# A change to a kernel

A Trainium2 kernel in raw Bass. Each change is traced through the code before it is run; then its result is given, and at the end why.

## The inputs

From the reference program:

~~~python
D_MODEL = 1024
BATCH = 1
SEQ = 1024
DEPTH = 1
CHUNK = 64
PLE_DIM = 256
EPS = 1e-6
LRU_WIDTH = D_MODEL // 2
LRU_BLOCKS = 8
LRU_BLOCK = LRU_WIDTH // LRU_BLOCKS
CONV_WIDTH = 4
LRU_C = 8.0
N_Q_HEADS = 8
N_KV_HEADS = 2
HEAD_DIM = 64
Q_GROUP = N_Q_HEADS // N_KV_HEADS
WINDOW = 128
WINDOW_CHUNKS = WINDOW // CHUNK
ATTN_WIDTH = N_Q_HEADS * HEAD_DIM
KV_WIDTH = N_KV_HEADS * HEAD_DIM
MIX_WIDTH = LRU_WIDTH + ATTN_WIDTH
IN_WIDTH = 2 * LRU_WIDTH + ATTN_WIDTH + 2 * KV_WIDTH
D_FF = 4 * D_MODEL
NEG_INF = -1e30
kernel_name = "hymba_rglru_swa_sink_alibi_block"
_drawn_inputs = setup_inputs
def setup_inputs(seed: int = 0) -> dict:
    key = jax.random.key(seed)
    ks = jax.random.split(key, 24)
    f32 = jnp.float32
    def nrm(k, shape, scale):
        return jax.random.normal(k, shape, f32) * scale
    def gain(k, shape):
        return 1.0 + 0.05 * jax.random.normal(k, shape, f32)
    a0 = jax.random.uniform(ks[10], (DEPTH, LRU_WIDTH), f32, 0.9, 0.999)
    base = a0 ** (1.0 / LRU_C)
    lam = jnp.log(base) - jnp.log1p(-base)
    return {
        "x": nrm(ks[0], (BATCH, SEQ, D_MODEL), 1.0),
        "p": nrm(ks[1], (DEPTH, BATCH, SEQ, PLE_DIM), 1.0),
        "g_mix": gain(ks[2], (DEPTH, D_MODEL)),
        "w_in": nrm(ks[3], (DEPTH, D_MODEL, IN_WIDTH), D_MODEL ** -0.5),
        "w_conv": nrm(ks[4], (DEPTH, CONV_WIDTH, LRU_WIDTH), CONV_WIDTH ** -0.5),
        "b_conv": nrm(ks[5], (DEPTH, LRU_WIDTH), 0.02),
        "w_lru_a": nrm(ks[6], (DEPTH, LRU_BLOCKS, LRU_BLOCK, LRU_BLOCK), LRU_BLOCK ** -0.5),
        "b_lru_a": nrm(ks[7], (DEPTH, LRU_WIDTH), 0.02),
        "w_lru_i": nrm(ks[8], (DEPTH, LRU_BLOCKS, LRU_BLOCK, LRU_BLOCK), LRU_BLOCK ** -0.5),
        "b_lru_i": nrm(ks[9], (DEPTH, LRU_WIDTH), 0.02),
        "lru_lambda": lam,
        "sinks": nrm(ks[11], (DEPTH, N_Q_HEADS), 0.5),
        "g_lru_out": gain(ks[12], (DEPTH, LRU_WIDTH)),
        "g_attn_out": gain(ks[13], (DEPTH, ATTN_WIDTH)),
        "w_out": nrm(ks[14], (DEPTH, MIX_WIDTH, D_MODEL), MIX_WIDTH ** -0.5),
        "g_ffn": gain(ks[15], (DEPTH, D_MODEL)),
        "w_ff1": nrm(ks[16], (DEPTH, D_MODEL, D_FF), D_MODEL ** -0.5),
        "w_ff2": nrm(ks[17], (DEPTH, D_FF, D_MODEL), D_FF ** -0.5),
        "g_ple": gain(ks[18], (DEPTH, D_MODEL)),
        "w_ple_gate": nrm(ks[19], (DEPTH, D_MODEL, D_MODEL), D_MODEL ** -0.5),
        "w_ple_proj": nrm(ks[20], (DEPTH, PLE_DIM, D_MODEL), PLE_DIM ** -0.5),
        "g_final": gain(ks[21], (D_MODEL,)),
    }
def setup_inputs(seed=0):
    import zlib
    import numpy as np
    out = dict(_drawn_inputs(seed))
    spreads = {}
    factors = {'b_lru_a': 21.369, 'b_lru_i': 8.0, 'g_ple': 25.929}
    for name, (base, spread) in spreads.items():
        noise = np.random.default_rng([zlib.crc32(name.encode()), seed]).standard_normal(out[name].shape)
        drawn = base * np.exp(spread * noise) if base else spread * noise
        out[name] = __import__('jax').numpy.asarray(drawn.astype(out[name].dtype))
    for name, factor in factors.items():
        out[name] = (out[name] * factor).astype(out[name].dtype)
    return out
~~~

## The kernel

This version passes the check below. Parts that the changes do not touch are left out, as marked.

~~~python
from contextlib import ExitStack
import numpy as np
import concourse.bass as bass
from concourse import mybir
F32 = mybir.dt.float32
F32R = mybir.dt.float32r
ALU = mybir.AluOpType
ACT = mybir.ActivationFunctionType
AX = mybir.AxisListType
P = 128
SEQ = 1024
D = 1024
KD = D // P
HALF = SEQ // 2
# ... lines 15 to 37 left out
PARTS = ((0, HALF), (HALF, HALF // 2), (HALF + HALF // 2, HALF // 2))
LAST = len(PARTS) - 1
# ... lines 40 to 48 left out
OUT_BANKS = 3
A_BANKS = (1, 2, 0, 3)
FIRST_FF = (1, 2, 0, 3)
GATE_AT = [5, 9, 13, 17]
H_MIX, H_LRU, H_ATT, H_PLE = 0, 16, 24, 32
SS_MIX, SS_LRU, SS_ATT, SS_FFN, SS_PLE, SS_FIN = 0, 2, 4, 6, 8, 10
SQ_TILES = [8, 8, 4, 4, 4, 4, 8, 8, 8, 8] + [12, 4, 4]
SQ_BY = [sum(SQ_TILES[:n + 1]) for n in range(len(SQ_TILES))]
RING = 2
GATE_TOKENS = (PARTS[0], (HALF, HALF), PARTS[1], PARTS[2])
CELLS = [(m, t) for t in (0, 1) for m in range(4)] + [(m, 0) for m in range(4, KD)] + [
# ... lines 60 to 66 stand in the diff
for _name, _n in (("g_mix", KD), ("w_conv", 4 * LT), ("b_conv", LT), ("b_lru_a", LT), ("b_lru_i", LT),
                  ("lru_lambda", LT), ("g_lru_out", LT), ("g_attn_out", LT), ("g_ffn", KD), ("g_ple", KD),
                  ("g_final", KD), ("sinks", 8)):
    VEC[_name] = slice(sum(v.stop - v.start for v in VEC.values()), sum(v.stop - v.start for v in VEC.values()) + _n)
NVEC = sum(v.stop - v.start for v in VEC.values())
def build(nc, x, p, vectors, gates_w, w_in, w_out, w_ff1, w_ff2, w_ple_gate, w_ple_proj, alibi, out):
    ctx = ExitStack()
    with ctx:
        KB = 1024
        base = -(-(nc.sbuf_base) // 32) * 32
        def at(name, offset, shape, dt=F32):
            return nc.alloc_sbuf_tensor_at(name, shape, dt, offset=base + offset)
        def sem(name):
            return ctx.enter_context(nc.semaphore(name))
        XT, HH, HL, WH, WL, ST = 0, 32 * KB, 64 * KB, 96 * KB, 112 * KB, 128 * KB
        T, Y, G, Q = 144 * KB, 160 * KB, 176 * KB, 192 * KB
        KV = 208 * KB
        xT = at("xT", XT, [P, KD, SEQ])
# ... lines 85 to 135 left out
        r_fin = at("r_fin", KV, [P, SEQ])
        sq2 = at("sq2", Q + 4 * KB, [P, RING, HALF])
# ... lines 138 to 140 left out
        for name, shape in (("r_mix", [P, SEQ]), ("ident", [P, P]), ("ones", [P, P]), ("vec", [P, NVEC]),
# ... lines 142 to 146 left out
        r_mix, ident, ones, vec = (small[n] for n in ("r_mix", "ident", "ones", "vec"))
# ... lines 148 to 150 left out
        (v_mix, v_conv, v_bconv, v_ba, v_bi, v_lam, v_lru, v_att, v_ffn, v_ple, v_fin, sink) = (
            vec[:, VEC[n]] for n in VEC)
        c_tanh, c_exp = lam[:, 4, :], lam[:, 5, :]
        bank = [ctx.enter_context(nc.psum_tensor(f"bank{i}", [P, HALF], F32)) for i in range(8)]
# ... lines 155 to 159 left out
        first_w_in, first_x_in, last_done = sem("first_w_in"), sem("first_x_in"), sem("last_done")
        first_high, first_low = sem("first_high"), sem("first_low")
        out_ready = [sem(f"out_ready{k}") for k in range(KD)]
        out_done = [sem(f"out_done{pair}") for pair in range(KD // 2)]
        consts, w_split, sq_used, p_ready, pool_chain = (
            sem(n) for n in ("consts", "w_split", "sq_used", "p_ready", "pool_chain"))
# ... lines 166 to 168 left out
        w_high, h_high, sq_done, rms_done, lam_exp, gates_sig, lru_tanh, lru_exp, lru_root = (
            sem(n) for n in ("w_high", "h_high", "sq_done", "rms_done", "lam_exp", "gates_sig", "lru_tanh",
                             "lru_exp", "lru_root"))
        gelu_done, vt_read, exp_done, pt0_read, u_high, pp_high, gate_sig, x_scaled = (
            sem(n) for n in ("gelu_done", "vt_read", "exp_done", "pt0_read", "u_high", "pp_high", "gate_sig",
                             "x_scaled"))
        dve_chain, lam_abs, lam_ready, h_ready, main_free, conv_done, lru_m2, state_done = (
            sem(n) for n in ("dve_chain", "lam_abs", "lam_ready", "h_ready", "main_free", "conv_done", "lru_m2",
                             "state_done"))
        y_done, y_normed, s_read, max_done, den_done, pt1_read, o_read, pads_ready = (
            sem(n) for n in ("y_done", "y_normed", "s_read", "max_done", "den_done", "pt1_read", "o_read",
                             "pads_ready"))
        att_normed, ffn_normed, ffn_high, ffn_ready = (
            sem(n) for n in ("att_normed", "ffn_normed", "ffn_high", "ffn_ready"))
        w1_in, w1_high, w1_split, s_made, w2_in, w2_high, w2_split, prod_done = (
            sem(n) for n in ("w1_in", "w1_high", "w1_split", "s_made", "w2_in", "w2_high", "w2_split", "prod_done"))
        p1_read, p5_read, u2_made, u3_made, c22_made, c12_made, c11_read, c21_made = (
            sem(n) for n in ("p1_read", "p5_read", "u2_made", "u3_made", "c22_made", "c12_made", "c11_read",
                             "c21_made"))
        t_made, t_high, t_ready = ({i: sem(f"{n}{i}") for i in (1, 2, 3, 4)} for n in ("t_made", "t_high", "t_ready"))
        relu_done, u_sq, u_ready, y_added, pp_ready, gate_scaled, x_gated, fin_ready = (
            sem(n) for n in ("relu_done", "u_sq", "u_ready", "y_added", "pp_ready", "gate_scaled", "x_gated",
                             "fin_ready"))
        def half(hf):
            return slice(hf * HALF, (hf + 1) * HALF)
        def w1_quarter(ring, q):
            return ring[:, FF_FIRST % 2, :].rearrange("p (k m c) -> p k m c", k=KD, m=2)[
                :, LT * (q // 2):LT * (q // 2 + 1), q % 2, :]
        def left(i, w, c):
            return (w1_quarter(w, 0), c[:, 1], c[:, 0], w1_quarter(w, 1), c[:, 2], w1_quarter(w, 2),
                    w1_quarter(w, 3))[i]
        def right(i, h, t):
            return (h[:, 0:LT, half(1)], t[2], t[1], t[3], h[:, LT:KD, half(0)], h[:, LT:KD, half(1)], t[4])[i]
        def unit_tile(u):
            return ring_tile(sq, SQ_BY[SS_ATT - 1] + u)
        def raw_h(k, hf):
# ... lines 205 to 217 left out
        def main_bank(g):
            if g < L0:
                return bank[g % IN_BANKS], g - IN_BANKS if g >= IN_BANKS else None
            if g < A0:
                i = (g - L0) % OUT_BANKS
                if g - L0 < OUT_BANKS:
                    return bank[i], max(q for q in range(L0) if q % IN_BANKS == i)
                return bank[i], g - OUT_BANKS
            i = A_BANKS[(g - A0) % 4]
            if g - A0 < 4:
                return bank[i], max(q for q in range(L0, A0) if (q - L0) % OUT_BANKS == i) if i < OUT_BANKS else None
            return bank[i], g - 4
# ... lines 230 to 235 left out
                eng.wait_ge(main_done, A0 + 12 + 4 * (n - IN_PIECES - 2))
        def tokens(part):
            return slice(PARTS[part][0], sum(PARTS[part]))
        def span(n):
            return (half(n % 2), HALF) if n < SS_FIN else (tokens(n - SS_FIN), PARTS[n - SS_FIN][1])
        def ring_tile(ring, q):
            return ring[:, q % RING, :] if q < SQ_BY[SS_FIN] else ring[:, q % RING, 0:PARTS[LAST][1]]
        def result(k, part):
            return xT[:, k, tokens(part)]
        def cell(q):
# ... lines 246 to 251 stand in the diff
            q = SQ_BY[n] - SQ_TILES[n] + i
            if n >= 2 and i == 0:
                eng.wait_ge(ss_done, n - 1)
            eng.wait_ge(sq_done, q + 1)
            if q >= 1:
                eng.wait_ge(sq_used, q)
            dst, src = total[:, span(n)[0]], ring_tile(ring, q)
            if i == 0:
                eng.tensor_copy(dst, src).then_inc(sq_used, 1)
            else:
                eng.tensor_tensor(dst, dst, src, ALU.add).then_inc(sq_used, 1)
        block = ctx.enter_context(nc.Block())
        @block.sync
        def _(sp):
            def load_x(i):
                hf, k = i // 4, 2 * (i % 4)
                sp.dma_start(xT[:, k:k + 2, half(hf)], x.rearrange("(k p) t -> p k t", p=P)[:, k:k + 2, half(hf)]
                             ).then_inc(x_in[i], 16)
            def load_half(s, src):
                if s >= STAGES:
                    sp.wait_ge(w_split, s - STAGES + 1)
                sp.dma_start(stage[:, s % STAGES, :], src).then_inc(stage_in[s % STAGES], 16)
# ... lines 274 to 276 left out
            sp.dma_start(stage[:, 0, 0:QP], w_in[0, 0, :, 0:QP]).then_inc(first_w_in, 16)
            sp.dma_start(vec[:, :], vectors).then_inc(vec_in, 16)
            sp.dma_start(xT[:, 0, half(0)], x[0:P, half(0)]).then_inc(first_x_in, 16)
            sp.dma_start(stage[:, 0, QP:HP], w_in[0, 0, :, QP:HP]).then_inc(stage_in[0], 16)
            sp.dma_start(xT[:, 1, half(0)], x[P:2 * P, half(0)]).then_inc(x_in[0], 16)
# ... lines 282 to 286 left out
            for n in range(1, IN_PIECES):
                load_piece(n, w_in, n)
                if n == 1:
                    sp.dma_start(gate_w[:, :, :, :], gates_w).then_inc(gatew_in, 16)
            load_piece(IN_PIECES, w_out, 0)
            sp.wait_ge(y_normed, LT)
            sp.dma_start(bias[:, :], alibi).then_inc(bias_in, 16)
# ... lines 294 to 297 left out
            def load_w1(b):
                for h in range(2):
                    sp.dma_start(w_raw[:, FF_FIRST % 2, h * HP:(h + 1) * HP], w_ff1[b, h]).then_inc(w1_in, 16)
            def load_w2(b):
                sp.wait_ge(ff2_done, 16 * b)
                for h in range(2):
                    sp.dma_start(w_raw[:, (FF_FIRST + 1) % 2, h * HP:(h + 1) * HP], w_ff2[b, h]).then_inc(w2_in, 16)
            sp.wait_ge(ff1_done, 4)
            load_w1(1)
            load_w2(1)
            with sp.Fori(2, FF_BLOCKS) as b:
                sp.wait_ge(prod_done, PRODUCTS * b - PRODUCTS)
                load_w1(b)
                load_w2(b)
            sp.wait_ge(prod_done, PRODUCTS * (FF_BLOCKS - 2) + 3)
            sp.dma_start(pT[:, :, :], p.rearrange("(k q) t -> q k t", q=P)).then_inc(p_in, 16)
            for h in range(2):
                sp.dma_start(pw_raw[:, h * HP:(h + 1) * HP], w_ple_proj[0, h]).then_inc(pw_in, 16)
            sp.wait_ge(prod_done, PRODUCTS * (FF_BLOCKS - 2) + 5)
            for i in range(GATE_PIECES):
                load_piece(GATE_FIRST + i, w_ple_gate, i)
            out_tiles = out.rearrange("(k p) t -> p k t", p=P)
            for part in range(LAST):
                for pair in range(KD // 2):
                    k = 2 * pair
                    sp.wait_ge(out_ready[k], part + 1)
# ... lines 324 to 336 stand in the diff
            pool.memset(ones[:, :], 1.0).then_inc(consts, 1)
            pool.memset(eps[:, :], EPS).then_inc(consts, 1)
            pool.wait_ge(pool_chain, 1)
            pool.affine_select(out=ident[:, :], in_=ident[:, :], compare_op=ALU.not_equal, fill=1.0,
                               base=0, pattern=[[-1, P]], channel_multiplier=1).then_inc(consts, 1)
            def low(s):
                n = s // 2
                pool.wait_ge(w_high, s + 1)
                o = (s % 2) * HP
                lo, hi = w_lo[:, slot(n), o:o + HP], w_hi[:, slot(n), o:o + HP]
# ... lines 347 to 350 left out
            def probs(u):
                pool.wait_ge(den_done, u + 1)
                e = prob[:, u % 2, :].rearrange("p (b k) -> p b k", k=P)
                pool.tensor_tensor(e, e, den[:, u % 2, :].unsqueeze(2).to_broadcast([P, 8, P]),
                                   ALU.mult).then_inc(p_ready, 1)
# ... lines 356 to 409 left out
            def w2_low(b):
                for h in range(2):
                    o = slice(h * HP, (h + 1) * HP)
# ... lines 413 to 424 left out
            sums(SS_PLE, sq2, acc2)
# ... lines 426 to 428 left out
            low(2 * (GATE_FIRST + 1) + 1)
            sums(SS_PLE + 1, sq2, acc2)
            def final_add(q):
                m, t, tok, _ = cell(q)
                if m == 0:
                    pool.wait_ge(ss_done, SS_PLE + t + 1)
                pool.wait_ge(sq_done, SQ_BY[SS_FIN - 1] + q + 1)
                pool.wait_ge(sq_used, SQ_BY[SS_FIN - 1] + q)
                dst = acc2[:, tok]
                if m == 0:
# ... lines 439 to 446 stand in the diff
                pe.matmul(o, whi, hh, start=first, stop=False, skip_group_check=onto)
                pe.matmul(o, whi, hl, start=False, stop=False, skip_group_check=onto)
                return pe.matmul(o, wlo, hh, start=False, stop=last, skip_group_check=onto)
            def group(g, n, kt, m, hf, k_h, h_first, ready, middle=None):
                cols = PIECE // kt
                o, before = main_bank(g)
                o = o[:, :]
                if before is not None:
                    pe.wait_ge(main_free, before + 1)
                for k in range(kt):
# ... lines 457 to 469 left out
            def first_groups(hf):
                g = 2 * hf
                for k in range(KD):
# ... lines 473 to 477 left out
                    for m in range(2):
                        c = k * 256 + m * P
                        last = passes(bank[g + m][:, :], w_hi[:, 0, c:c + P], w_lo[:, 0, c:c + P],
# ... lines 481 to 483 left out
            def sum_rows(n, total, b):
                pe.wait_ge(sq_used, SQ_BY[n])
                if n >= 1:
                    pe.wait_ge(rms_done, n)
                tok, width = span(n)
                pe.matmul(bank[b][:, 0:width], ones[:, :], total[:, tok], start=True, stop=True
                          ).then_inc(ss_done, 1)
            def gates(j):
                pe.wait_ge(gw_split, 1)
                for hf in range(2):
                    pe.wait_ge(gx_low, 2 * j + hf + 1)
                    for i in range(2):
# ... lines 496 to 500 left out
                        passes(bank[b][:, :], gw_hi[:, i, j, :], gw_lo[:, i, j, :], gx_hi[:, half(hf)],
                               gx_lo[:, half(hf)], True, True).then_inc(gates_done, 1)
            def turn_v(i):
# ... lines 504 to 509 left out
                for c in range(4 * i, 4 * i + 4):
                    last = pe.transpose(bank[6 + i % 2][:, (c % 4) * P:(c % 4 + 1) * P],
                                        vT[:, c * CHUNK:c * CHUNK + P], ident[:, :])
                last.then_inc(vt_done, 1)
            def scores(u):
# ... lines 515 to 519 left out
                for cp in range(2):
                    c = 2 * u + cp
                    for a in range(2):
                        for g in range(NKV):
                            r = slice(g * HD, (g + 1) * HD)
                            last = pe.matmul(bank[4 + g][:, (2 * cp + a) * P:(2 * cp + a + 1) * P],
# ... lines 526 to 529 left out
            def turn_p(u):
                pe.wait_ge(p_ready, u + 1)
                for g in range(NKV):
# ... lines 533 to 536 left out
                    for i in range(4):
                        last = pe.transpose(bank[6 + g][:, i * P:(i + 1) * P],
                                            prob[:, u % 2, (4 * g + i) * P:(4 * g + i + 1) * P], ident[:, :])
                    last.then_inc(pt_done, 1)
            def values(u):
# ... lines 542 to 547 left out
                for cp in range(2):
                    v, c = v_win(2 * u + cp)
                    for g in range(NKV):
                        last = pe.matmul(bank[3][g * HD:(g + 1) * HD, cp * 256:(cp + 1) * 256],
# ... lines 552 to 597 left out
            def product(b, i):
                o = bank[(0, 1, 3, 2, 3, 0, 2)[i]][:, :]
# ... lines 600 to 612 left out
            def ff2(b):
                for hf in range(2):
                    pe.wait_ge(u_ready, 4 * b + (2 * hf + 2 + RING_FREE))
                    for m in range(KD):
                        q = KD * hf + m
                        o = bank[4 + q % 4][:, :]
                        pe.wait_ge(y_added, 16 * b + (q + 1))
# ... lines 620 to 624 left out
            pe.sem_inc(relu_done, 4)
            pe.sem_inc(y_added, 4)
            pe.wait_ge(rms_done, SS_ATT + 2)
            pe.wait_ge(w_split, 2 * (FF_FIRST + 1))
            for hf in range(2):
                for m in range(2):
                    pe.wait_ge(relu_done, 2 * hf + m + 1)
                pe.wait_ge(main_free, A0 + (14, 16)[hf])
                for k, m in [(k, m) for k in range(KD) for m in range(2)]:
# ... lines 634 to 636 left out
                    last = passes(bank[FIRST_FF[2 * hf + m]][:, :], w_hi[:, n1, c:c + P], w_lo[:, n1, c:c + P],
# ... lines 638 to 645 left out
            pe.wait_ge(relu_done, 4 + 4)
# ... lines 647 to 663 left out
            def gate(q, middle=None):
                m, t, tok, width = cell(q)
                n = GATE_FIRST + m // 2
                if q >= 4:
                    pe.wait_ge(gate_scaled, q - 3)
                elif q < 2:
                    pe.wait_ge(pp_kept, 4 + q + 1)
                o = bank[GATE_BANKS[q % 4]][:, 0:width]
# ... lines 672 to 682 left out
            def project(j, m, tok, width):
                if j == 0:
                    pe.wait_ge(pw_ready, 2)
                if j in (0, KD):
                    pe.wait_ge(pp_ready, 2 + 2 * (j // KD))
                if j < KD:
                    o = bank[j % 4]
                    if j >= 4:
                        pe.wait_ge(pp_kept, j - 3)
                else:
                    o = bank[2 + j % 2]
                    if j < KD + 2:
                        pe.wait_ge(pp_kept, j - 1)
                    else:
                        pe.wait_ge(x_gated, 2 * CELLS.index(LATE_CELLS[j - KD - 2]) + 1)
                for k in range(2):
                    c = k * D + m * P
                    last = passes(o[:, 0:width], pw_hi[:, c:c + P], pw_lo[:, c:c + P],
# ... lines 701 to 704 left out
            pe.wait_ge(y_added, 4 + 16 * FF_BLOCKS)
            sum_rows(SS_PLE, acc2, 4)
            for q in range(0, len(CELLS), 2):
                gate(q)
                gate(q + 1, (lambda: sum_rows(SS_FIN + 1, acc2, 4)) if q == 16 else None)
                for i in (q, q + 1):
                    m, t, tok, width = cell(i)
                    if t > 0:
                        project(KD + LATE_CELLS.index(CELLS[i]), m, tok, width)
                if q == 2:
                    sum_rows(SS_PLE + 1, acc2, 4)
                if q == 12:
# ... lines 717 to 725 stand in the diff
        @block.scalar
        def _(act):
            def high(s):
                n = s // 2
                act.wait_ge(stage_in[s % STAGES], stage_count(s))
                o = (s % 2) * HP
                hi = w_hi[:, slot(n), o:o + HP]
                act.activation(hi, stage[:, s % STAGES, :], ACT.Copy).then_inc(w_high, 1)
            def stage_count(s):
                return 16 * (s // STAGES + 1)
            def split_high(i, src, scale, k, hf):
# ... lines 737 to 739 left out
                if scale is None:
                    act.activation(dst, src, ACT.Copy).then_inc(h_high, 1)
                else:
                    act.activation(dst, src, ACT.Copy, scale=scale).then_inc(h_high, 1)
            def square(q, ring, src):
                if q >= RING:
                    act.wait_ge(sq_used, q - RING + 1)
                act.activation(ring_tile(ring, q), src, ACT.Square).then_inc(sq_done, 1)
            def unit_square(u):
                act.wait_ge(o_read, u + 1)
                square(SQ_BY[SS_ATT - 1] + u, sq, qT[:, 2 * u:2 * u + 2, :, :].rearrange("p c j q -> p (c j q)"))
            def root(n, b, dst, width):
                act.wait_ge(ss_done, n + 1)
                tok, cols = span(n)
                act.activation(dst[:, tok], bank[b][:, 0:cols], ACT.Sqrt, bias=eps[:, 0:1],
                               scale=1.0 / width).then_inc(rms_done, 1)
            act.wait_ge(consts, 3)
            act.activation(lam[:, 2, :], ones[:, 0:LT], ACT.Square)
            act.wait_ge(first_w_in, 16)
            act.activation(w_hi[:, 0, 0:QP], stage[:, 0, 0:QP], ACT.Copy).then_inc(first_high, 1)
            act.wait_ge(vec_in, 16)
            act.wait_ge(first_x_in, 16)
            for hf in range(2):
                for k in range(KD):
                    if (k % 2 == 0) if hf or k > 1 else (k == 1):
                        act.wait_ge(x_in[4 * hf + k // 2], 16)
                    split_high(H_MIX + KD * hf + k, xT[:, k, half(hf)], v_mix[:, k:k + 1], k, hf)
                    square(KD * hf + k, sq, xT[:, k, half(hf)])
                    if hf == 0 and k == 0:
                        act.wait_ge(stage_in[0], 16)
                        act.activation(w_hi[:, 0, QP:HP], stage[:, 0, QP:HP], ACT.Copy).then_inc(w_high, 1)
# ... lines 771 to 778 left out
            act.activation(lam[:, 1, :], lam[:, 0, :], ACT.Exp, scale=-1.0).then_inc(lam_exp, 1)
            act.wait_ge(gatew_in, 16)
            act.activation(gw_hi[:, :, :, :], gate_w[:, :, :, :], ACT.Copy).then_inc(gw_high, 1)
            def gate_input_high(j):
# ... lines 783 to 785 left out
                for hf in range(2):
                    act.activation(gx_hi[:, half(hf)], yl(j)[:, half(hf)], ACT.Copy).then_inc(gx_high, 1)
            def lru_gates(j):
                if j >= 1:
                    act.wait_ge(state_done, j)
                for hf in range(2):
                    for i, (dst, bv) in enumerate(((lru_r, v_ba), (lru_i, v_bi))):
                        act.wait_ge(gates_done, 4 * j + 2 * hf + i + 1)
                        act.activation(dst[:, half(hf)], bank[4 + 2 * hf + i][:, :], ACT.Sigmoid,
# ... lines 795 to 797 left out
                act.activation(lru_u[:, :], lru_r[:, :], ACT.Tanh, scale=c_tanh[:, j:j + 1]).then_inc(lru_tanh, 1)
                act.wait_ge(lru_tanh, j + 1)
                act.activation(lru_r[:, :], lru_r[:, :], ACT.Exp, scale=c_exp[:, j:j + 1]).then_inc(lru_exp, 1)
            for g in range(IN_GROUPS):
# ... lines 802 to 817 left out
                if g in (20, 21):
                    hf = g - 20
                    act.wait_ge(state_done, LT)
                    for j in range(LT):
                        act.wait_ge(y_done, j + 1)
                        square(SQ_BY[SS_LRU + hf] - 4 + j, sq, yl(j)[:, half(hf)])
                if g in (22, 23):
                    root(SS_LRU + g - 22, 5, r_lru, LRU)
                if 21 <= g < 25:
# ... lines 827 to 830 left out
                    act.activation(v[:, c:c + 4, :], bank[6 + i % 2][:, :].rearrange("p (c d) -> p c d", d=P), ACT.Copy
# ... lines 832 to 852 left out
            for u in range(UNITS):
# ... lines 854 to 856 left out
                act.activation(probT[:, 0:512], bank[6][:, :], ACT.Copy).then_inc(pt0_read, 1)
# ... lines 858 to 878 left out
            def ffn_split(k, hf):
                act.wait_ge(ffn_normed, KD * hf + k + 1)
                act.activation(h_hi[:, k, half(hf)], raw_h(k, hf), ACT.Copy).then_inc(ffn_high, 1)
            def ffn_square(k, hf):
                act.wait_ge(main_free, A0 + 8 * hf + k + 1)
                square(SQ_BY[SS_FFN + hf] - 8 + k, sq, xT[:, k, half(hf)])
# ... lines 885 to 914 left out
            def rectify(j):
                act.wait_ge(ff1_done, j + 1)
                if j >= 2:
                    act.wait_ge(u_ready, RING_FREE + j - 1)
                act.activation(relu[:, j % 2, :], bank[FIRST_FF[j]][:, :], ACT.Relu).then_inc(relu_done, 1)
                act.wait_ge(relu_done, 4 + j + 1)
                act.activation(u_hi[:, j % 2, half(j // 2)], relu[:, j % 2, :], ACT.Square).then_inc(u_high, 1)
                act.activation(usq[:, j % 2, :], relu[:, j % 2, :], ACT.Square).then_inc(u_sq, 1)
            rectify(0)
            rectify(1)
            def t_high_part(i):
                for k in range(LT):
# ... lines 927 to 929 left out
                    act.activation(t_hi[i][:, k, :], t_raw[i][:, k, :], ACT.Copy).then_inc(t_high[i], 1)
            def w1_high_part(b, i):
# ... lines 932 to 935 left out
                act.activation(left(i, w_hi, s_hi), left(i, w_raw, s_raw), ACT.Copy).then_inc(w1_high, 1)
            def hidden_high(b, i, src):
                act.wait_ge(u_sq, 4 * b + (RING_FREE + i + 1))
                act.activation(u_hi[:, (1, 0, 0, 1)[i], half((0, 0, 1, 1)[i])], src, ACT.Copy).then_inc(u_high, 1)
            def embedding_high():
                act.wait_ge(p_in, 16)
                for i in range(4):
                    act.activation(pT_hi[:, i % 2, half(i // 2)], pT[:, i % 2, half(i // 2)], ACT.Copy
                                   ).then_inc(pp_high, 1)
                act.wait_ge(pw_in, 32)
                for h in range(2):
                    o = slice(h * HP, (h + 1) * HP)
                    act.activation(pw_hi[:, o], pw_raw[:, o], ACT.Copy).then_inc(pw_high, 1)
            def ff_block(b, last=False):
                done = PRODUCTS * b - PRODUCTS
                act.wait_ge(prod_done, done + 1)
                act.wait_ge(u_ready, 4 * b + RING_FREE)
                act.activation(relu[:, 0, :], bank[0][:, :], ACT.Copy).then_inc(p1_read, 1)
                act.wait_ge(prod_done, done + 3)
                act.activation(relu[:, 1, :], bank[3][:, :], ACT.Copy).then_inc(p5_read, 1)
                act.wait_ge(w2_in, 32 * b)
                for h in range(2):
                    o = slice(h * HP, (h + 1) * HP)
                    act.activation(w_hi[:, (FF_FIRST + 1) % 2, o], w_raw[:, (FF_FIRST + 1) % 2, o], ACT.Copy
# ... lines 960 to 963 left out
                act.activation(late[:, 0, :], bank[0][:, :], ACT.Relu).then_inc(c11_read, 1)
# ... lines 965 to 985 left out
            def ple_high(k, hf):
                act.wait_ge(y_added, 4 + 16 * (FF_BLOCKS - 1) + KD * hf + k + 1)
                split_high(H_PLE + KD * hf + k, xT[:, k, half(hf)], v_ple[:, k:k + 1], k, hf)
                square(SQ_BY[SS_PLE + hf] - 8 + k, sq2, xT[:, k, half(hf)])
            def keep(m):
                act.wait_ge(ple_done, m + 1)
                act.activation(kept[:, m, :], bank[m % 4][:, :], ACT.Copy).then_inc(pp_kept, 1)
# ... lines 993 to 1007 left out
                ple_high(k, 1)
            def sigmoid(q):
                act.wait_ge(gate_scaled, q + 1)
                g = gt[:, q % 2, 0:cell(q)[3]]
                act.activation(g, g, ACT.Sigmoid).then_inc(gate_sig, 1)
            def final_square(q):
                m, _, tok, _ = cell(q)
                act.wait_ge(x_gated, 2 * (q + 1))
                act.wait_ge(sq_used, SQ_BY[SS_FIN - 1] + q - 1)
                act.activation(cell_square(q), xT[:, m, tok], ACT.Square).then_inc(sq_done, 1)
# ... lines 1018 to 1024 stand in the diff
                sigmoid(q)
                if q == 3:
                    root(SS_PLE + 1, 4, r_mix, D)
                if q in (5, 7):
                    act.wait_ge(gate_done, q + 1)
                    gate_high(GATE_FIRST + 2 + (q == 7))
                if q == len(CELLS) - 1:
                    final_square(q - 1)
                    final_scale(KD - 2)
                    final_square(q)
# ... lines 1035 to 1048 stand in the diff
            def link(ins):
                chained[0] += 1
                ins.then_inc(dve_chain, 1)
                dve.wait_ge(dve_chain, chained[0])
            def split_low(i, src, scale, k, hf):
                dve.wait_ge(h_high, i + 1)
                o, hi = h_lo[:, k, half(hf)], h_hi[:, k, half(hf)]
                if H_ATT <= i < H_PLE:
                    o, hi = by_chunk(o), by_chunk(hi)
                if scale is None:
                    dve.tensor_tensor(o, src, hi, ALU.subtract).then_inc(h_ready, 1)
                else:
                    dve.scalar_tensor_tensor(out=o, in0=src, scalar=scale, in1=hi, op0=ALU.mult,
# ... lines 1062 to 1068 left out
            def invert(n, dst):
                dve.wait_ge(rms_done, n + 1)
                link(dve.reciprocal(dst[:, span(n)[0]], dst[:, span(n)[0]]))
            def evac(g):
# ... lines 1073 to 1085 left out
                dve.tensor_tensor(dst, src, r, ALU.mult).then_inc(main_free, 1)
            def decay():
                dve.wait_ge(lam_exp, 1)
                e, z, z2, s = lam[:, 1, :], lam[:, 2, :], lam[:, 3, :], lam[:, 0, :]
                link(dve.tensor_scalar(z, e, 2.0, None, ALU.add))
                link(dve.reciprocal(z, z))
                link(dve.tensor_tensor(z, z, e, ALU.mult))
                link(dve.tensor_tensor(z2, z, z, ALU.mult))
                link(dve.tensor_scalar(s, z2, 1.0 / 15.0, None, ALU.mult))
                for d in (13.0, 11.0, 9.0, 7.0, 5.0, 3.0):
                    link(dve.scalar_tensor_tensor(out=s, in0=s, scalar=1.0 / d, in1=z2, op0=ALU.add, op1=ALU.mult))
                link(dve.scalar_tensor_tensor(out=s, in0=s, scalar=1.0, in1=z, op0=ALU.add, op1=ALU.mult))
                link(dve.tensor_scalar(e, v_lam, -1.0, 0.0, ALU.mult, ALU.max))
                link(dve.scalar_tensor_tensor(out=s, in0=s, scalar=2.0, in1=e, op0=ALU.mult, op1=ALU.add))
                dve.tensor_scalar(c_tanh, s, 4.0, None, ALU.mult).then_inc(dve_chain, 1)
                chained[0] += 1
                dve.wait_ge(dve_chain, chained[0])
                dve.tensor_scalar(c_exp, s, -8.0, None, ALU.mult).then_inc(lam_ready, 1)
            def conv(j):
# ... lines 1105 to 1108 left out
                link(dve.tensor_scalar(o, x_j, v_conv[:, 12 + j:13 + j], v_bconv[:, j:j + 1], ALU.mult, ALU.add))
                for s in (1, 2, 3):
                    c = 4 * (3 - s) + j
                    ins = dve.scalar_tensor_tensor(out=o[:, s:], in0=x_j[:, 0:SEQ - s], scalar=v_conv[:, c:c + 1],
                                                   in1=o[:, s:], op0=ALU.mult, op1=ALU.add)
                    if s < 3:
                        link(ins)
                    else:
                        ins.then_inc(conv_done, 1)
            def decays(j):
                dve.wait_ge(lru_exp, j + 1)
                link(dve.scalar_tensor_tensor(out=lru_u[:, :], in0=lru_r[:, :], scalar=1.0, in1=lru_u[:, :],
                                              op0=ALU.add, op1=ALU.mult))
                link(dve.tensor_scalar(lru_r[:, :], lru_u[:, :], -1.0, 1.0, ALU.mult, ALU.add))
                link(dve.scalar_tensor_tensor(out=lru_u[:, :], in0=lru_r[:, :], scalar=1.0, in1=lru_u[:, :],
                                              op0=ALU.add, op1=ALU.mult))
# ... lines 1125 to 1127 left out
                link(dve.tensor_tensor(yl(j), lru_i[:, :], yl(j), ALU.mult))
            def states(j):
                dve.wait_ge(lru_root, j + 1)
                link(dve.tensor_tensor(yl(j), yl(j), lru_u[:, :], ALU.mult))
                dve.tensor_tensor_scan(yl(j), lru_r[:, :], yl(j), 0.0, ALU.mult, ALU.add).then_inc(state_done, 1)
# ... lines 1133 to 1138 left out
            for k in range(KD):
                split_low(H_MIX + k, xT[:, k, half(0)], v_mix[:, k:k + 1], k, 0)
# ... lines 1141 to 1145 left out
            dve.scalar_tensor_tensor(out=lam[:, 0, :], in0=v_lam, scalar=-1.0, in1=v_lam, op0=ALU.mult,
                                     op1=ALU.max).then_inc(lam_abs, 1)
            link(dve.tensor_scalar(nsink[:, :], sink, -1.0, None, ALU.mult))
            for k in range(KD):
                split_low(H_MIX + KD + k, xT[:, k, half(1)], v_mix[:, k:k + 1], k, 1)
# ... lines 1151 to 1160 left out
            def multiply_y(j):
                dve.wait_ge(gelu_done, j + 1)
                dve.wait_ge(state_done, j + 1)
                dve.tensor_tensor(yl(j), yl(j), gl[:, j, :], ALU.mult).then_inc(y_done, 1)
            def norm_y(hf):
                for j in range(LT):
                    dve.wait_ge(sq_done, SQ_BY[SS_LRU + hf] - 3 + j)
                    dve.scalar_tensor_tensor(out=yl(j)[:, half(hf)], in0=yl(j)[:, half(hf)],
                                             scalar=v_lru[:, j:j + 1], in1=r_lru[:, half(hf)],
                                             op0=ALU.mult, op1=ALU.mult).then_inc(y_normed, 1)
# ... lines 1171 to 1174 left out
            def softmax_front(u):
# ... lines 1176 to 1178 left out
                for g in range(NKV):
                    dve.wait_ge(s_done, 2 * u + g + 1)
                    dve.scalar_tensor_tensor(
                        out=s[:, g * 512:(g + 1) * 512].rearrange("p (c k) -> p c k", c=2),
                        in0=bank[4 + g][:, :].rearrange("p (c k) -> p c k", c=2), scalar=HD ** -0.5,
                        in1=bias[:, g * 256:(g + 1) * 256].unsqueeze(1).to_broadcast([P, 2, 256]),
                        op0=ALU.mult, op1=ALU.add).then_inc(s_read, 1)
                dve.wait_ge(s_read, 2 * u + 2)
                blocks = s.rearrange("p (b k) -> p b k", k=P)
                if u == 0:
                    for g in range(NKV):
                        link(dve.memset(s[:, g * 512:g * 512 + 256].rearrange("p (a k) -> p a k", a=2)[:, :, 0:PAD],
                                        NEG_INF))
                nm, sm = nmax[:, u % 2, :], smax[:, u % 2, :]
                link(dve.tensor_reduce(nm, blocks, AX.X, ALU.max))
                link(dve.scalar_tensor_tensor(out=nm, in0=nm, scalar=-1.0, in1=nsink[:, :], op0=ALU.mult,
                                              op1=ALU.min))
                dve.tensor_tensor(sm, sink, nm, ALU.add).then_inc(max_done, 1)
            def softmax_sum(u):
                dve.wait_ge(exp_done, 9 * (u + 1))
                d = den[:, u % 2, :]
                link(dve.tensor_tensor(d, d, esink[:, u % 2, :], ALU.add))
                dve.reciprocal(d, d).then_inc(den_done, 1)
            def read_o(u):
                dve.wait_ge(o_done, u + 1)
                dve.tensor_copy(qT[:, 2 * u:2 * u + 2, :, :],
                                bank[3][:, :].rearrange("p (c j q) -> p c j q", c=2, q=CHUNK)).then_inc(o_read, 1)
            def add_l(g):
                n, hf, m = g // 8, (g % 8) // 4, g % 4
                dve.wait_ge(main_done, L0 + g + 1)
                dst = xT[:, 4 * n + m, half(hf)]
# ... lines 1210 to 1233 left out
            def unit_sum(u):
                q, c = SQ_BY[SS_ATT - 1] + u, 2 * CHUNK
                if u % 4 == 0:
                    dve.wait_ge(ss_done, SS_ATT - 1 + u // 4)
                dve.wait_ge(sq_done, q + 1)
                dve.wait_ge(sq_used, q)
                dve.tensor_reduce(by_chunk(acc[:, u * c:(u + 1) * c]),
                                  unit_tile(u).rearrange("p (c j q) -> p c q j", c=2, j=LT), AX.X, ALU.add
                                  ).then_inc(sq_used, 1)
            def att_norm(hf, tiles=range(LT)):
                for j in tiles:
                    dve.wait_ge(sq_done, SQ_BY[SS_ATT + hf])
                    dve.scalar_tensor_tensor(out=q_tile(j, hf), in0=q_tile(j, hf), scalar=v_att[:, j:j + 1],
                                             in1=by_chunk(r_mix[:, half(hf)]), op0=ALU.mult, op1=ALU.mult
# ... lines 1248 to 1262 left out
            for u in range(UNITS):
# ... lines 1264 to 1271 left out
                dve.tensor_copy(probT[:, 512:1024], bank[7][:, :]).then_inc(pt1_read, 1)
# ... lines 1273 to 1287 left out
            def add_a(g):
                hf, k = g // 8, g % 8
                dve.wait_ge(main_done, A0 + g + 1)
                dst = xT[:, k, half(hf)]
                dve.tensor_tensor(dst, main_bank(A0 + g)[0][:, :], dst, ALU.add).then_inc(main_free, 1)
            def ffn_norm(k, hf):
                dve.scalar_tensor_tensor(out=raw_h(k, hf), in0=xT[:, k, half(hf)], scalar=v_ffn[:, k:k + 1],
                                         in1=r_ffn[:, half(hf)], op0=ALU.mult, op1=ALU.mult).then_inc(ffn_normed, 1)
# ... lines 1296 to 1338 left out
            dve.sem_inc(u_sq, RING_FREE)
            dve.sem_inc(u_ready, RING_FREE)
            dve.sem_inc(u_high, RING_FREE)
            def hidden_low(j):
                dve.wait_ge(u_sq, RING_FREE + j + 1)
                dve.wait_ge(u_high, RING_FREE + j + 1)
                dve.tensor_tensor(u_lo[:, j % 2, half(j // 2)], usq[:, j % 2, :], u_hi[:, j % 2, half(j // 2)],
                                  ALU.subtract).then_inc(u_ready, 1)
            def t_make(i, k):
                n11, n12, n21, n22 = (raw[0][1][:, k, :], raw[0][0][:, k, :], raw[1][1][:, k, :], raw[1][0][:, k, :])
                if i == 3:
                    dve.wait_ge(ff1_done, 2)
                    dve.wait_ge(ffn_normed, LT + k + 1)
                    ins = dve.tensor_tensor(t_raw[3][:, k, :], n22, n12, ALU.subtract)
                elif i == 1:
                    dve.wait_ge(ffn_ready, k + 1)
                    dve.wait_ge(ffn_normed, KD + k + 1)
                    ins = dve.tensor_tensor(t_raw[1][:, k, :], n12, n11, ALU.subtract)
                elif i == 2:
                    dve.wait_ge(ffn_ready, LT + k + 1)
                    dve.wait_ge(t_made[1], k + 1)
                    ins = dve.tensor_tensor(t_raw[2][:, k, :], n22, t_raw[1][:, k, :], ALU.subtract)
                else:
                    dve.wait_ge(ffn_ready, KD + LT + k + 1)
                    dve.wait_ge(t_made[2], k + 1)
                    ins = dve.tensor_tensor(t_raw[4][:, k, :], n21, t_raw[2][:, k, :], ALU.subtract)
# ... lines 1365 to 1369 left out
            def square_up(c):
                return dve.scalar_tensor_tensor(out=c, in0=c, scalar=0.0, in1=c, op0=ALU.max, op1=ALU.mult
                                                ).then_inc(u_sq, 1)
            def strassen_low(b, i, src):
                dve.wait_ge(u_high, 4 * b + (RING_FREE + i + 1))
                m, hf = (1, 0, 0, 1)[i], (0, 0, 1, 1)[i]
                dve.tensor_tensor(u_lo[:, m, half(hf)], src, u_hi[:, m, half(hf)], ALU.subtract
                                  ).then_inc(u_ready, 1)
            def hidden(b):
# ... lines 1379 to 1383 left out
                dve.tensor_tensor(u2, bank[1][:, :], u2, ALU.add).then_inc(u2_made, 1)
                dve.wait_ge(prod_done, done + 4)
                dve.wait_ge(u2_made, b)
                dve.tensor_tensor(u3, bank[2][:, :], u2, ALU.add).then_inc(u3_made, 1)
# ... lines 1388 to 1393 left out
                dve.tensor_tensor(c12, bank[3][:, :], u2, ALU.add).then_inc(c12_made, 1)
# ... lines 1395 to 1401 left out
                dve.tensor_tensor(c21, bank[2][:, :], u2, ALU.add).then_inc(c21_made, 1)
# ... lines 1403 to 1406 left out
            def add_ff(b, q):
                hf, m = q // KD, q % KD
                dve.wait_ge(ff2_done, 16 * b + (q + 1))
                dst = xT[:, m, half(hf)]
                dve.tensor_tensor(dst, bank[4 + q % 4][:, :], dst, ALU.add).then_inc(y_added, 1)
# ... lines 1412 to 1438 left out
            for q in range(16):
                add_ff(FF_BLOCKS - 1, q)
                if 2 <= q < 6:
                    k, hf = q % 2, q // 2 - 1
                    dve.wait_ge(pp_high, q - 1)
                    dve.tensor_tensor(pT_lo[:, k, half(hf)], pT[:, k, half(hf)], pT_hi[:, k, half(hf)],
                                      ALU.subtract).then_inc(pp_ready, 1)
                elif q in (6, 7):
                    o = slice((q - 6) * HP, (q - 5) * HP)
                    dve.wait_ge(pw_high, q - 5)
                    dve.tensor_tensor(pw_lo[:, o], pw_raw[:, o], pw_hi[:, o], ALU.subtract).then_inc(pw_ready, 1)
                elif q >= KD:
                    k = q - KD
                    split_low(H_PLE + k, xT[:, k, half(0)], v_ple[:, k:k + 1], k, 0)
            for i in range(6):
                split_low(H_PLE + KD + i, xT[:, i, half(1)], v_ple[:, i:i + 1], i, 1)
            invert(SS_PLE, r_mix)
            def gate_scale(q):
                _, _, tok, width = cell(q)
                dve.wait_ge(gate_done, q + 1)
                if q >= 2:
                    dve.wait_ge(x_gated, 2 * (q - 1))
                dve.tensor_tensor(gt[:, q % 2, 0:width], bank[GATE_BANKS[q % 4]][:, 0:width], r_mix[:, tok], ALU.mult
                                  ).then_inc(gate_scaled, 1)
            def gate_add(q):
                m, t, tok, width = cell(q)
                g, x_q = gt[:, q % 2, 0:width], xT[:, m, tok]
# ... lines 1466 to 1469 left out
                else:
                    j = KD + LATE_CELLS.index(CELLS[q])
                    dve.wait_ge(ple_done, j + 1)
                    projected = bank[2 + j % 2][:, 0:width]
                dve.tensor_tensor(g, projected, g, ALU.mult).then_inc(x_gated, 1)
                dve.wait_ge(x_gated, 2 * q + 1)
                dve.tensor_tensor(x_q, x_q, g, ALU.add).then_inc(x_gated, 1)
            def out_tile(k, part):
                dve.scalar_tensor_tensor(out=result(k, part), in0=xT[:, k, tokens(part)], scalar=v_fin[:, k:k + 1],
                                         in1=r_fin[:, tokens(part)], op0=ALU.mult, op1=ALU.mult
                                         ).then_inc(out_ready[k], 1)
            for q in range(0, len(CELLS), 2):
                gate_scale(q)
                if q == 0:
                    for i in range(6, KD):
                        split_low(H_PLE + KD + i, xT[:, i, half(1)], v_ple[:, i:i + 1], i, 1)
                if q == 14:
                    invert(SS_FIN, r_fin)
# ... lines 1488 to 1498 left out
                if q in (4, 6):
                    for h in range(2):
                        w_low(2 * (GATE_FIRST + 2 + (q == 6)) + h)
                if q == 14:
                    for k in (0, 1):
                        out_tile(k, 0)
                if q == 16:
                    invert(SS_FIN + 1, r_fin)
                    for k in (5, 6, 7):
                        out_tile(k, 0)
                    for k in range(3):
# ... lines 1510 to 1519 stand in the diff
    from concourse.bass_utils import run_bass_kernel_spmd
    f = {n: np.asarray(a) for n, a in inputs.items()}
    def pieces(w, kt):
        rows, cols = w.shape
        c = PIECE // kt
        w = w.reshape(rows // (kt * P), 2, kt // 2, P, cols // c, c)
        return np.ascontiguousarray(w.transpose(0, 4, 1, 3, 2, 5).reshape(-1, 2, P, HP))
    heads = np.arange(ATT).reshape(NKV, NQ // NKV, HD).transpose(1, 0, 2).ravel()
    w_in = f["w_in"][0]
    o2, o3 = 2 * LRU, 2 * LRU + ATT
# ... lines 1530 to 1565 left out
~~~

## The check

Each version is built for the chip and then run in the instruction-level simulator with its race detector on. The run must end, and the outputs must be finite and agree with the reference within bounds. A version can fail by a data race, a semaphore race, a deadlock, NaN or inf, wrong values, a read of memory that it has not written, or a refusal by the build. The simulator fills memory that was never written with NaN and refuses most reads of bytes that still belong to an earlier tile.

## Change 1, to the kernel above

~~~diff
--- before.py
+++ after.py
@@ -60,7 +60,8 @@
     (m, t) for t in (2, 3) for m in range(4, KD)]
 LATE_CELLS = [c for c in CELLS if c[1] > 0]
 GATE_BANKS = (0, 1, 5, 6)
-LAST_STORES = (slice(0, 2), slice(2, 4), slice(4, 6), slice(6, 7), slice(7, 8))
+SP_STORES, ACT_STORES = (slice(0, 2), slice(4, 6)), (slice(2, 4), slice(6, 8))
+POOL_OUT, DVE_OUT = (6, 7), range(6)
 RING_FREE = 2
 PRODUCTS = 7
 VEC = {}
@@ -246,6 +247,11 @@
             m, t = CELLS[q]
             first, width = GATE_TOKENS[t]
             return m, t, slice(first, first + width), width
+        def scaled(k):
+            width = PARTS[LAST][1]
+            if k in POOL_OUT:
+                return xT[:, k, tokens(LAST)]
+            return bank[(7, 0, 1)[k // 2]][:, k % 2 * width:(k % 2 + 1) * width]
         def cell_square(q):
             return sq2[:, (SQ_BY[SS_FIN - 1] + q) % RING, 0:cell(q)[3]]
         def add_square(eng, n, i, ring, total):
@@ -324,13 +330,13 @@
                     sp.wait_ge(out_ready[k + 1], part + 1)
                     sp.dma_start(out_tiles[:, k:k + 2, tokens(part)], result(slice(k, k + 2), part)
                                  ).then_inc(out_done[pair], 16)
-            for run in LAST_STORES:
+            for run in SP_STORES:
                 for k in range(run.start, run.stop):
                     sp.wait_ge(out_ready[k], LAST + 1)
                 sp.dma_start(out_tiles[:, run, tokens(LAST)], result(run, LAST)).then_inc(last_done, 16)
             for pair in range(KD // 2):
                 sp.wait_ge(out_done[pair], 16 * LAST)
-            sp.wait_ge(last_done, 16 * len(LAST_STORES))
+            sp.wait_ge(last_done, 16 * (len(SP_STORES) + len(ACT_STORES)))
         @block.gpsimd
         def _(pool):
             pool.memset(ident[:, :], 0.0).then_inc(pool_chain, 1)
@@ -439,8 +445,13 @@
                     pool.tensor_copy(dst, cell_square(q)).then_inc(sq_used, 1)
                 else:
                     pool.tensor_tensor(dst, dst, cell_square(q), ALU.add).then_inc(sq_used, 1)
-            for q in range(len(CELLS) - 1):
+            for q in range(len(CELLS) - 2):
                 final_add(q)
+            pool.wait_ge(x_scaled, KD)
+            pool.wait_ge(fin_ready, 1)
+            for k in POOL_OUT:
+                pool.tensor_tensor(result(k, LAST), xT[:, k, tokens(LAST)], r_fin[:, tokens(LAST)], ALU.mult
+                                   ).then_inc(out_ready[k], 1)
         @block.tensor
         def _(pe):
             def passes(o, whi, wlo, hh, hl, first, last, onto=False):
@@ -717,9 +728,11 @@
                     sum_rows(SS_FIN, acc2, 4)
             n = SS_FIN + LAST
             tok, width = span(n)
-            pe.wait_ge(sq_used, SQ_BY[n] - 1)
+            pe.wait_ge(sq_used, SQ_BY[n] - 2)
             pe.wait_ge(rms_done, n)
             pe.matmul(bank[4][:, 0:width], ones[:, :], acc2[:, tok], start=True, stop=False)
+            pe.wait_ge(sq_done, SQ_BY[n] - 1)
+            pe.matmul(bank[4][:, 0:width], ones[:, :], ring_tile(sq2, SQ_BY[n] - 2), start=False, stop=False)
             pe.wait_ge(sq_done, SQ_BY[n])
             pe.matmul(bank[4][:, 0:width], ones[:, :], ring_tile(sq2, SQ_BY[n] - 1), start=False, stop=True
                       ).then_inc(ss_done, 1)
@@ -1018,7 +1031,7 @@
             def final_scale(k):
                 act.wait_ge(sq_done, SQ_BY[SS_FIN - 1] + CELLS.index((k, 1 if k < 4 else 3)) + 1)
                 x_k = xT[:, k, tokens(LAST)]
-                act.activation(x_k, x_k, ACT.Copy, scale=v_fin[:, k:k + 1]).then_inc(x_scaled, 1)
+                act.activation(scaled(k), x_k, ACT.Copy, scale=v_fin[:, k:k + 1]).then_inc(x_scaled, 1)
             for q in range(len(CELLS)):
                 if q in (14, 17):
                     root(SS_FIN + (q == 17), 4, r_fin, D)
@@ -1035,14 +1048,16 @@
                 elif q % 2 == 1:
                     final_square(q - 1)
                     final_square(q)
-                if q in (15, 16):
-                    for k in (2 * (q - 15), 2 * (q - 15) + 1):
+                if 16 <= q < 19:
+                    for k in (2 * (q - 16), 2 * (q - 16) + 1):
                         final_scale(k)
-                if q == 18:
-                    final_scale(4)
-                    final_scale(5)
             root(SS_FIN + LAST, 4, r_fin, D)
             final_scale(KD - 1)
+            for run in ACT_STORES:
+                for k in range(run.start, run.stop):
+                    act.wait_ge(out_ready[k], LAST + 1)
+                act.dma_start(out.rearrange("(k p) t -> p k t", p=P)[:, run, tokens(LAST)], result(run, LAST)
+                              ).then_inc(last_done, 16)
         @block.vector
         def _(dve):
             chained = [0]
@@ -1510,10 +1525,11 @@
                         out_tile(k, 1)
             dve.wait_ge(rms_done, SS_FIN + LAST + 1)
             r_last = r_fin[:, tokens(LAST)]
-            link(dve.reciprocal(r_last, r_last))
-            for k in range(KD):
-                dve.wait_ge(x_scaled, KD if k == KD - 1 else KD - 1)
-                dve.tensor_tensor(result(k, LAST), xT[:, k, tokens(LAST)], r_last, ALU.mult
+            dve.reciprocal(r_last, r_last).then_inc(fin_ready, 1)
+            dve.wait_ge(fin_ready, 1)
+            dve.wait_ge(x_scaled, KD - 2)
+            for k in DVE_OUT:
+                dve.tensor_tensor(result(k, LAST), scaled(k), r_last, ALU.mult
                                   ).then_inc(out_ready[k], 1)
 def kernel(**inputs):
     import concourse.bacc as bacc
~~~

### Trace

**Step 1. The hunks, in order.**
- Constants: `LAST_STORES` is replaced by `SP_STORES`, `ACT_STORES`, `POOL_OUT = (6, 7)` and `DVE_OUT = range(6)`.
- New `scaled(k)`: k in 0..5 maps to banks 7, 0, 1, two 256-column halves each; k = 6, 7 stay in `xT`.
- SP: two last stores instead of five; the final wait on `last_done` is 16·(2+2) = 64.
- Pool: `final_add` runs for q 0..17 rather than 0..18, then two multiplies increment `out_ready[6]` and `out_ready[7]`.
- PE: the last row sum waits `sq_used` at one less and adds a middle matmul from `sq2` into bank 4.
- ACT: `final_scale` writes `scaled(k)`. Calls move to q = 16, 17, 18, and two output DMAs are added.
- DVE: the last reciprocal increments `fin_ready`. DVE waits `x_scaled` at 6 and produces k 0..5.

**Step 2. Counts.** `CELLS` holds (0..3, 0) at q 0–3, (0..3, 1) at 4–7, (4..7, 0) at 8–11, (4..7, 2) at 12–15 and (4..7, 3) at 16–19. `SQ_BY[9]` is 64, then 76, 80, 84. That gives 20 final squares, numbered 64 to 83. With n = 12, `SQ_BY[n] - 2` is 82.

**Step 3. Does the last sum still contain each square once?** Tokens 768..1023 take cells 4–7 (all of 512..1023) and 16–19. Pool's last add is q = 17, which brings `sq_used` to 64 + 18 = 82. PE waits for 82 and multiplies `acc2[:, tok]` with `start=True`. It then waits `sq_done` 83 and reads ring slot 82 % 2 = 0 (cell 18), then 84 and slot 1 (cell 19). `cell_square` writes width 256 and `ring_tile` reads 0:256. The group flags are True/False, False/False, False/True, all in bank 4 with no other matmul between. Eight squares are each counted once.

**Step 4. Can a ring slot be overwritten, or a waiter starve?** `final_square(18)` waits `sq_used` at 64 + 17 = 81, which means cell 16 in slot 0 was consumed. `final_square(19)` waits 82, so cell 17 in slot 1 was consumed. The most that any printed line demands is 82, and Pool supplies 82. The earlier `sum_rows` calls need 76 and 80. Bank 4 is protected from the previous root by `pe.wait_ge(rms_done, n)` with n = 12.

**Step 5. Order of the scales on ACT.** q = 16 does k 0, 1; q = 17 does 2, 3; q = 18 does 4, 5. q = 19 does square 18, scale 6, square 19, and scale 7 follows the root. Their waits are `sq_done` 69, 70, 71, 72, 81, 82, 83, 84. At q = 18 squares through cell 17 have been issued, so 82 is reachable. Scale 6 wants 83 and comes after square 18. No instruction waits on a later one of its own queue.

**Step 6. Is bank 7 free at q = 16?** Its last printed tenant is `ff2`, via `bank[4 + q % 4]`, read by `add_ff`. ACT's `ple_high(k, 1)` for k = 7 waits `y_added` at 4 + 16·(FF_BLOCKS−1) + 16, after every such read. Gates use banks 0, 1, 5, 6; late projections use `bank[2 + j % 2]`; sums use bank 4. Omitted `gate` lines 672–682 are unseen, but the printed assignment of `o` comes from `GATE_BANKS`.

**Step 7. Are banks 0 and 1 free?** Bank 0 last holds gate 16. ACT writes it at q = 17, after `sigmoid(16)` waited `gate_scaled` 17, so DVE had read it. Bank 1 last holds gate 17; it is written at q = 18, after `sigmoid(17)` waited for 18. Gates 18 and 19 go to banks 5 and 6. Early projections on `bank[j % 4]` were copied out before gates were allowed in, by `pp_kept`. In banks 0 and 1 here, a collision would need two engines on one bank and quadrant, and neither bank has another printed user.

**Step 8. DVE reads of those banks.** The wait is `dve.wait_ge(x_scaled, KD - 2)`, that is 6. Only ACT increments `x_scaled`, and the Trainium skill's PSUM page calls the ScalarE queue strict FIFO. The first six increments are k 0..5, so all three banks are complete and ACT does not write them again. ACT's remaining PSUM access is bank 4. Each multiply has one PSUM input and one SBUF input, with an fp32 SBUF output. The scales write fp32, a 4-byte dtype, which the same page requires for PSUM.

**Step 9. Does overwriting `xT` hit a reader?** DVE writes `xT[:, k, 768:1024]` for k 0..5. The square and the scale read it on ACT, and each scale waits for its square through `sq_done`; the `x_scaled` wait covers both. SP's stores of parts 0 and 1 read tokens 0..767, which are disjoint.

**Step 10. Pool's products.** Inputs and output lie in SBUF, so Pool needs no PSUM. `x_scaled` 8 covers the in-place scales of 6 and 7. `fin_ready` 1 follows the reciprocal of `r_fin` tokens 768..1023. DVE and Pool both only read `r_fin` afterwards. Cells of each Q7 core keep their own partitions, and k = 6 and k = 7 are disjoint.

**Step 11. Is `fin_ready` already in use?** It was declared before the change, and no printed line other than the new ones increments it. An earlier increment in omitted DVE lines 1488–1498 would let the wait at 1 pass early. Nothing printed shows one, so this stays unseen. The `link` count is unaffected, because the replaced call leaves `dve_chain` consistently.

**Step 12. Two engines increment `out_ready[6]` and `out_ready[7]`.** DVE gives 1 and 2 from `out_tile`; Pool gives 3. Could Pool's increment stand in for DVE's second? The part 1 tiles precede the reciprocal in DVE's FIFO, and Pool waits for that reciprocal through `fin_ready`. Value 2 therefore always comes from DVE, and SP's wait at 2 cannot be met by a wrong increment. ACT's wait at 3 needs Pool.

**Step 13. Stores.** SP covers k 0–1 and 4–5, ACT covers 2–3 and 6–7: all eight, each once. ACT may issue a plain HWDGE copy. `last_done` receives four times 16 from two issuers. The DMA page warns that partial counts of a shared semaphore say nothing, but the only wait is for the full 64, which needs every increment. ACT's waits on `out_ready` depend on Pool and DVE, which depend on ACT instructions earlier in its queue, so there is no cycle.

**Step 14. Weighing.** No fault was found on the printed lines. The riskiest new accesses are ACT's writes into banks 0 and 1, closed by `act.wait_ge(gate_scaled, q + 1)`. The remaining doubts are hidden uses of `fin_ready` or bank 7. The forecast is that the version should pass.

Verdict before the run: it passes the check (chance of passing: 88 in 100).

### Result

The version passed the check. It also gave the right result on a Trainium2 chip.

## Why change 1 passed

A near version failed with a data race:

~~~text
PsumBankConflict: PSUM bank conflict (core 0): DVE READ(bank7) and the earlier Activation READ(bank7) both use PSUM bank 7, partitions 0-31, and nothing orders them: the earlier instruction is Activation instruction #634 and engine DVE is only synchronized with Activation instructions through #632.
Prior Instruction I-4553 : ACT Activation wait:S[fin_ready]>=1 out=[dt.float32@r_fin_104_set+768:[[1024, 128], [1, 256]]] in=[dt.float32@bank7_set:[[512, 128], [1, 256]], 0, 1, 0] func=ActivationFunctionType.Copy  update:S[fin_copied]++1
[cut]
~~~

From that version to this one (the hunks that bear on the fault; one other is left out):

~~~diff
--- before.py
+++ after.py
@@ -248,4 +248,9 @@
             first, width = GATE_TOKENS[t]
             return m, t, slice(first, first + width), width
+        def scaled(k):
+            width = PARTS[LAST][1]
+            if k in POOL_OUT:
+                return xT[:, k, tokens(LAST)]
+            return bank[(7, 0, 1)[k // 2]][:, k % 2 * width:(k % 2 + 1) * width]
         def cell_square(q):
             return sq2[:, (SQ_BY[SS_FIN - 1] + q) % RING, 0:cell(q)[3]]
@@ -444,5 +449,5 @@
                 final_add(q)
             pool.wait_ge(x_scaled, KD)
-            pool.wait_ge(fin_copied, 1)
+            pool.wait_ge(fin_ready, 1)
             for k in POOL_OUT:
                 pool.tensor_tensor(result(k, LAST), xT[:, k, tokens(LAST)], r_fin[:, tokens(LAST)], ALU.mult
@@ -1027,5 +1032,5 @@
                 act.wait_ge(sq_done, SQ_BY[SS_FIN - 1] + CELLS.index((k, 1 if k < 4 else 3)) + 1)
                 x_k = xT[:, k, tokens(LAST)]
-                act.activation(x_k, x_k, ACT.Copy, scale=v_fin[:, k:k + 1]).then_inc(x_scaled, 1)
+                act.activation(scaled(k), x_k, ACT.Copy, scale=v_fin[:, k:k + 1]).then_inc(x_scaled, 1)
             for q in range(len(CELLS)):
                 if q in (14, 17):
@@ -1044,14 +1049,9 @@
                     final_square(q - 1)
                     final_square(q)
-                if q in (15, 16):
-                    for k in (2 * (q - 15), 2 * (q - 15) + 1):
+                if 16 <= q < 19:
+                    for k in (2 * (q - 16), 2 * (q - 16) + 1):
                         final_scale(k)
-                if q == 18:
-                    final_scale(4)
-                    final_scale(5)
             root(SS_FIN + LAST, 4, r_fin, D)
             final_scale(KD - 1)
-            act.wait_ge(fin_ready, 1)
-            act.activation(r_fin[:, tokens(LAST)], bank[7][:, 0:PARTS[LAST][1]], ACT.Copy).then_inc(fin_copied, 1)
             for run in ACT_STORES:
                 for k in range(run.start, run.stop):
@@ -1525,10 +1525,10 @@
                         out_tile(k, 1)
             dve.wait_ge(rms_done, SS_FIN + LAST + 1)
-            r_last = bank[7][:, 0:PARTS[LAST][1]]
-            dve.reciprocal(r_last, r_fin[:, tokens(LAST)]).then_inc(fin_ready, 1)
+            r_last = r_fin[:, tokens(LAST)]
+            dve.reciprocal(r_last, r_last).then_inc(fin_ready, 1)
             dve.wait_ge(fin_ready, 1)
-            dve.wait_ge(x_scaled, KD - 1)
+            dve.wait_ge(x_scaled, KD - 2)
             for k in DVE_OUT:
-                dve.tensor_tensor(result(k, LAST), xT[:, k, tokens(LAST)], r_last, ALU.mult
+                dve.tensor_tensor(result(k, LAST), scaled(k), r_last, ALU.mult
                                   ).then_inc(out_ready[k], 1)
 def kernel(**inputs):
~~~

The place most likely to break is the use of PSUM banks by two engines at the tail. `scaled(k)` makes ACT write banks 7, 0 and 1 for k 0..5, and DVE reads them. `dve.wait_ge(x_scaled, KD - 2)` waits for all six writes. After them ACT touches only bank 4, in the last `root`, and DVE waits for that through `rms_done`. Before the writes, `sigmoid(16)` and `sigmoid(17)` wait for `gate_scaled` 17 and 18, so DVE has finished reading gates 16 and 17 from banks 0 and 1.

The near version kept the reciprocal in bank 7. Once `fin_ready` reached 1, ACT copied bank 7 to `r_fin` while DVE read it as `r_last`. DVE's waits, `rms_done` and `x_scaled` at 7, came from instructions before that copy; only Pool waited for `fin_copied`. The message names the ACT read, #634, and says that DVE was synchronized only through #632. The DVE instruction is cut off; likely it is the first product. The deciding rule is in the message and in the Trainium skill's PSUM page: two engines may not overlap on one bank and quadrant, two reads included. Here `r_last` stays in SBUF and the copy is gone. The near version's behaviour on a chip: not run.

The trace in hindsight. The forecast was right. Steps 7 and 8 decided it: bank reuse is guarded by `gate_scaled`, DVE's reads by `x_scaled` 6, and ACT's only later PSUM access is bank 4. The counts hold when recomputed: `SQ_BY` 64, 76, 80, 84; scale waits 69 to 72 and 81 to 84; `last_done` 64. Step 11 rested on left-out lines for `fin_ready`, step 6 on unseen lines of `gate` for bank 7, and step 12 partly on unseen `out_tile` calls. The pass shows that none of these broke this run under the checker.

To carry over. When a change moves a tile-sized intermediate into PSUM, list every engine's access to that bank, reads included, and find the wait that orders each pair from different engines; two reads after one shared semaphore are not ordered with each other.
